# RWKV-7 style time mixing, attention with sinks, two gated feed-forward blocks

A Trainium2 kernel in raw Bass, and a series of changes to it. Each change is traced through the code, then its result is given.

The kernel works on activations as eight 128-row tiles over 1024 tokens and forms its dense products from high and low parts, with TensorE multiplying, ScalarE rounding and applying activations, VectorE doing elementwise work, and GPSIMD issuing loads and sharing additions. The time-mixing part walks eight head pairs, the middle six in a hardware loop, and each body runs four rounds of fourteen steps. A round interleaves the triangular inverse of coming chunks (`stage`/`evac`), the recurrence over the state `S` (`scan`), the preparation of the next piece (`prep`) and the output of an earlier one (`post`). Each engine runs its own part of this schedule, and counting semaphores such as `s_ready`, `ds_full`, `zw_f` and `bon_e` order every buffer and PSUM bank between them. Attention and two feed-forward blocks follow with residual additions split between VectorE and GPSIMD.

## The inputs

The reference program's inputs, by name, type and shape:

~~~text
x: float32 [1, 1024, 1024]
norm_g: float32 [2, 4, 1024]
rwkv_x_mix: float32 [1, 6, 1024]
rwkv_w_rkv: float32 [1, 3, 1024, 1024]
rwkv_w0: float32 [1, 1024]
rwkv_w1: float32 [1, 1024, 64]
rwkv_w2: float32 [1, 64, 1024]
rwkv_a0: float32 [1, 1024]
rwkv_a1: float32 [1, 1024, 64]
rwkv_a2: float32 [1, 64, 1024]
rwkv_v0: float32 [0, 1024]
rwkv_v1: float32 [0, 1024, 32]
rwkv_v2: float32 [0, 32, 1024]
rwkv_g1: float32 [1, 1024, 128]
rwkv_g2: float32 [1, 128, 1024]
rwkv_k_k: float32 [1, 1024]
rwkv_k_a: float32 [1, 1024]
rwkv_r_k: float32 [1, 16, 64]
rwkv_lnx_w: float32 [1, 1024]
rwkv_lnx_b: float32 [1, 1024]
rwkv_w_o: float32 [1, 1024, 1024]
attn_w_qkv: float32 [1, 1024, 1536]
attn_b_qkv: float32 [1, 1536]
attn_sinks: float32 [1, 16]
attn_w_o: float32 [1, 1024, 1024]
attn_b_o: float32 [1, 1024]
ffn_w_gate_up: float32 [2, 1024, 5632]
ffn_w_down: float32 [2, 2816, 1024]
~~~

## The kernel

This version passes the check below. Parts that the changes do not touch are left out, as marked.

~~~python
from contextlib import ExitStack
import numpy as np
import concourse.bass as bass
from concourse import mybir
F32 = mybir.dt.float32
F32R = mybir.dt.float32r
ALU = mybir.AluOpType
ACT = mybir.ActivationFunctionType
AX_X = mybir.AxisListType.X
LN_EXP = "natural_log_exp_and_others"
P = 128
D = 1024
T = 1024
KT = D // P
HALF = 512
D_FF = 2816
FG = D_FF // (2 * P)
HD = 64
C = 64
NHP = D // P
DECAY = float(np.exp(-0.5))
RMS_EPS = 1e-6
GN_EPS = 64e-5
SCALE = HD ** -0.5
NKV = 4
NB = T // P
LN_SHIFT = 17
N_RKV, N_LORA, N_WO = 0, 24, 27
N_F0 = N_WO + 8
N_QKV = N_F0 + 6 * FG
N_AO = N_QKV + 12
N_F1 = N_AO + 8
N_ALL = N_F1 + 6 * FG
MIX_LAST = (7, 15, 23, 24, 25)
G0, MIX, W0, A0, KK, KA, RK, LNW, LNB = 0, 64, 112, 120, 128, 136, 144, 152, 160
BQKV, BO, SINK, EPS_RMS, EPS_GN, KSH = 168, 180, 188, 204, 205, 206
NPAR = 207
def shape_constants():
# ... lines 39 to 47 left out
    rst = np.tile((np.arange(HALF) % C != 0).astype(np.float32), (P, 1))
# ... lines 49 to 69 left out
def build_program(nc, xT, wt, par, lora2, cbase, crw, cat, out):
    ctx = ExitStack()
    with ctx:
        def keep(stack, name, shape, dt=F32):
            return stack.enter_context(nc.sbuf_tensor(name, shape, dt))
        def sem(name):
            return ctx.enter_context(nc.semaphore(name))
# ... lines 77 to 87 left out
        ps = ctx.enter_context(nc.psum_tensor("ps", [P, 4, T], F32))
# ... lines 89 to 115 left out
        TT = [[keep(s_b, f"TT{a}{g}", [P, 2, 2, P]) for g in range(2)] for a in range(2)]
# ... lines 117 to 123 left out
        SA = [keep(s_b, f"SA{g}", [P, P]) for g in range(2)]
        S = keep(s_b, "S", [P, P])
        SP = keep(s_b, "SP", [P, P])
# ... lines 127 to 143 left out
        rkv_d = nc.dram_tensor("rkv_scratch", [3, NHP, P, T], F32).ap()
        x_d = nc.dram_tensor("x_scratch", [P, KT, T], F32).ap()
# ... lines 146 to 187 left out
            def __init__(self, eng, s):
                self.eng, self.s, self.n, self.r = eng, s, 0, 0
            def link(self, ins):
                self.n += 1
                ins.then_inc(self.s, 1)
                self.eng.wait_ge(self.s, self.r + self.n)
        def bank(b):
            return ps[:, b // 2, (b % 2) * HALF:(b % 2) * HALF + HALF]
        def halves():
            return [(0, HALF), (HALF, T)]
        def inv_bank(s, g):
            return (2 * s + g) % 3
# ... lines 200 to 205 left out
        def xs(kt):
            return (tmp if kt % 4 < 2 else sqb)[:, kt % 2, :]
        def wait_x(eng, n):
            eng.wait_ge(x_odd if n % 2 else x_ready, n // 2 + 1)
# ... lines 210 to 228 left out
        def _(pool):
# ... lines 230 to 233 left out
            def lo_part(b, kt):
                pool.wait_ge(xhi_ready, b + kt + 1)
                pool.tensor_tensor(xl[:, kt, :], xs(kt), xh[:, kt, :].bitcast(F32), ALU.subtract).then_inc(x_odd, 1)
            def lo_odd(b):
                for kt in range(1, KT, 2):
                    lo_part(b, kt)
# ... lines 240 to 246 left out
                def spill(i, u):
                    pool.wait_ge(o_full[u], i + 4 * j + 1)
                    pool.dma_start(rkv_d[j][2 * i + u], ost[:, u, :]).then_inc(o_dma[u], 16)
# ... lines 250 to 262 left out
            def load_piece(hp, pc, first):
                r = 2 * hp + pc
                if not first:
                    pool.wait_ge(prep_done, r)
                if pc == 0:
                    if not first:
                        pool.wait_ge(za_f, r)
                    pool.dma_start(l2[:], lora2[hp][:, 0:2, :]).then_inc(l_in, 16)
                if not first:
                    pool.wait_ge(bon_e, r)
                if not (first or (pc == 1 and type(hp) is int and hp == 0)):
                    pool.wait_ge(st_full[2], 8 * hp + 4 * pc - 4)
                cols = slice(pc * HALF, pc * HALF + HALF)
# ... lines 276 to 278 left out
            def load_g(hp, first):
                if not first:
                    pool.wait_ge(g_f, 2 * hp)
                pool.dma_start(l2g[:], lora2[hp][:, 2, :]).then_inc(lg_in, 16)
            def merge_masks(k, a, nopr):
                for g in range(2):
                    pool.wait_ge(st_evac[1], 2 * k + g + 1)
                    if not nopr:
                        pool.wait_ge(st_full[12], 2 * k + g - 1)
                    for lv in range(3):
# ... lines 289 to 291 left out
            def body(hp, first, last):
                load_piece(hp, 1, False)
                merge_masks(4 * hp + 1, 1, False)
                load_g(hp, first)
                merge_masks(4 * hp + 2, 0, False)
                if not last:
                    load_piece(hp + 1, 0, False)
                merge_masks(4 * hp + 3, 1, False)
                if not last:
                    merge_masks(4 * hp + 4, 0, False)
            load_piece(0, 0, True)
            pool.wait_ge(a_in, 16)
            merge_masks(0, 0, True)
            body(0, True, False)
            with pool.Fori(1, NHP - 1) as hp:
                body(hp, False, False)
            body(NHP - 1, False, True)
            pool.wait_ge(z_ready, 16)
            pool.wait_ge(ds_full, 16 * NHP)
            pool.wait_ge(e_ready, 2 * 32)
            pool.dma_start(x[:], xT).then_inc(x_in, 16)
            def residual_odd(i):
                for kt in range(1, KT, 2):
                    pool.wait_ge(scaled, KT * i + kt)
                    pool.tensor_tensor(x[:, kt, :], x[:, kt, :], y[:, kt, :], ALU.add).then_inc(res_odd, 1)
            def ffn_zero(i):
                pool.wait_ge(res_done, KT // 2 * (i + 1))
                pool.wait_ge(res_odd, KT // 2 * (i + 1))
                pool.memset(y[:], 0.0).then_inc(y_zero, 1)
            pool.wait_ge(x_in, 16)
            residual_odd(0)
            lo_odd(6 * KT)
            ffn_zero(0)
            residual_odd(1)
            pool.wait_ge(res_done, KT // 2 * 2)
            pool.wait_ge(res_odd, KT // 2 * 2)
            pool.dma_start(x_d, x[:]).then_inc(x_out, 16)
            lo_odd(7 * KT)
            pool.wait_ge(x_out, 16)
            pool.wait_ge(xn_ready, KT * 2)
            pool.dma_start(ca[:], cat).then_inc(a_in, 16)
            pool.memset(kd[:, :, 0:P], 0.0)
            pool.memset(vt[:, 0, :, :], 0.0).then_inc(pad_r, 1)
            for it in range(NB * NKV):
                pool.wait_ge(den_r, it + 1)
                for i in range(4):
                    p_i = sc[:, it % 3, i * 2 * P:(i + 1) * 2 * P]
                    ins = pool.tensor_scalar(p_i, p_i, st[:, it % 3, 5, i:i + 1], None, ALU.mult)
                ins.then_inc(p_n, 1)
# ... lines 341 to 348 left out
        def _(pe):
            pe.wait_ge(c_in, 32)
            def dense(n, r, slot, free, xb, count_x=False):
                pe.wait_ge(w_split, n + r + 1)
                if free is not None:
                    pe.wait_ge(mm_evac, free + r)
                for kt in range(KT):
                    if xb is not None:
                        wait_x(pe, xb + kt)
                    for j, (a, b) in enumerate(((wh, xh), (wh, xl), (wl, xh))):
# ... lines 359 to 365 left out
            def stats_y(i):
                pe.wait_ge(acc_done, (KT - 1) * (i + 1))
                for lo, hi in halves():
                    ins = pe.matmul(ps[:, 3, lo:hi], ones, rstd[:, lo:hi], start=True, stop=True)
                ins.then_inc(sum_full, 1)
# ... lines 371 to 378 left out
            def rkv(j, t, r):
                n = 8 * j + t
                if n >= 4:
                    pe.wait_ge(o_full[t % 2], (n - 4) // 2 + 1 + 2 * r)
                dense(n, 4 * r, t % 4, None, KT * j, True)
# ... lines 384 to 393 left out
            def mm(o, a, b, start, stop=True):
                return pe.matmul(o, a, b, start=start, stop=stop, skip_group_check=True)
            def stage(s, g, k, a, nopr):
                b = bank(inv_bank(s, g))
                ps_, pg, back = prior(s, g)
                if not (back and nopr):
                    pe.wait_ge(st_evac[ps_], 2 * (k - back) + pg + 1)
                cols = slice(a * 256 + g * P, a * 256 + g * P + P)
                if s < 2:
                    hh = slice(HD * s, HD * s + HD)
                    for i, L in enumerate((Bt, Kt)):
                        for j, R in enumerate((At, Rt)):
                            ins = mm(b[:, (2 * i + j) * P:(2 * i + j + 1) * P], L[hh, pcs, cols], R[hh, pcs, cols], i + j == 0)
                elif s == 2:
                    for i, src in enumerate((vin, Bt, Kt)):
                        ins = pe.transpose(b[:, i * P:(i + 1) * P], src[:, pcs, cols], ident)
                elif s == 3:
                    pe.wait_ge(dt_ready, 2 * k + g + 1)
                    for i in range(2):
                        ins = pe.transpose(b[:, i * P:(i + 1) * P], Dt[g][:, i, :], ident)
                elif s == 4:
                    pe.wait_ge(st_evac[3], 2 * k + g + 1)
                    for i in range(2):
                        mm(b[:, i * P:(i + 1) * P], Dn[g][:, i, :], Dt[g][:, i, :], i == 0)
                        ins = mm(b[:, (2 + i) * P:(3 + i) * P], Dt[g][:, i, :], Dn[g][:, i, :], False)
                elif s == 5:
                    pe.wait_ge(st_evac[4], 2 * k + g + 1)
                    pe.wait_ge(x1_ready, 2 * k + g + 1)
                    for i in range(2):
                        mm(b[:, i * P:(i + 1) * P], D2[g][:, 1, i, :], TT[a][g][:, 0, i, :], i == 0)
                        ins = mm(b[:, (2 + i) * P:(3 + i) * P], D2[g][:, 0, i, :], D2[g][:, 1, i, :], False)
                elif s == 6:
                    pe.wait_ge(st_evac[5], 2 * k + g + 1)
                    for i in range(2):
                        ins = mm(b[:, i * P:(i + 1) * P], Dn[g][:, i, :], TT[a][g][:, 0, i, :], i == 0)
                elif s == 7:
                    pe.wait_ge(st_evac[6], 2 * k + g + 1)
                    for i in range(2):
                        ins = pe.transpose(b[:, i * P:(i + 1) * P], TT[a][g][:, 0, i, :], ident)
                elif s % 2 == 0:
                    pe.wait_ge(e_ready, 2 * k + g + 1)
                    pe.wait_ge(st_evac[s - 1], 2 * k + g + 1)
                    for i in range(2):
                        ins = mm(b[:, i * P:(i + 1) * P], Et[g][:, (s - 8) // 2, i, :], TT[a][g][:, 1, i, :], i == 0)
                else:
                    pe.wait_ge(st_evac[s - 1], 2 * k + g + 1)
                    for i in range(2):
                        ins = mm(b[:, i * P:(i + 1) * P], Wm[g][:, i, :], TT[a][g][:, 0, i, :], i == 0)
                        if s < 13:
                            ins = mm(b[:, (2 + i) * P:(3 + i) * P], TT[a][g][:, 0, i, :], Wm[g][:, i, :], False)
                ins.then_inc(st_full[s], 1)
            def scan(f, hp, u, first):
                c, ph = f // 3, f % 3
                g, p = c // 2, c % 2
                a, pc = u % 2, u // 2
                n = 16 * hp + 4 * u + c
                tp = slice(C * p, C * p + C)
                base = a * 256 + g * P
                cols = slice(base + C * p, base + C * p + C)
                sc, yb = bank(B_SC), bank(B_Y)
                sm, tk = Sm[a][g], tok[a][g]
                if ph == 0:
                    if c == 0:
                        pe.wait_ge(st_evac[13], 2 * (4 * hp + u) + 2)
                        if a == 0 and not (first and pc == 0):
                            pe.wait_ge(y_sb, 2 * hp + pc)
                    pe.wait_ge(s_ready, n + 1)
                    mm(sc[tp, 0:P], At[:, pc, cols], S[:], True)
                    for i in range(2):
                        hh = slice(HD * i, HD * i + HD)
                        ins = mm(sc[tp, hh], sm[:, i, 2, tp], tk[:, 0, hh], False)
                    ins.then_inc(rhs_full, 1)
                elif ph == 1:
                    mm(yb[:, cols], S[:], Rt[:, pc, cols], c == 0 and a == 0)
                    pe.wait_ge(rhs_sbr, n + 1)
                    for i in range(2):
                        ins = mm(sc[tp, P + HD * i:P + HD * i + HD], TT[a][g][:, 0, i, tp],
                                 rhs_sb[:, HD * i:HD * i + HD], i == 0)
                    ins.then_inc(sa_full, 1)
                else:
                    pe.wait_ge(sa_sbr, n + 1)
                    mm(sc[:, 2 * P:3 * P], tk[tp, 1, :], SA[g][tp, :], True)
                    mm(sc[:, 2 * P:3 * P], tk[tp, 2, :], tk[tp, 0, :], False).then_inc(ds_full, 1)
                    if p == 1:
                        for i in range(2):
                            hh = slice(HD * i, HD * i + HD)
                            mm(yb[hh, base:base + P], SA[g][:, hh], sm[:, i, 1, :], False)
                            ins = mm(yb[hh, base:base + P], tk[:, 0, hh], sm[:, i, 3, :], False)
                        ins.then_inc(y_tile, 1)
            def is0(v, below=1):
                return type(v) is int and v < below
            def prep(e, r, hp, pc):
                cols = slice(pc * HALF, pc * HALF + HALF)
                if e == 0:
                    if not is0(r):
                        pe.wait_ge(bon_e, r)
                    pe.wait_ge(l_in, 16 * (hp + 1))
                    mm(bank(B_AUX0), l2[:, 0, :], lor[:, 0, cols], True).then_inc(zw_f, 1)
                    if not is0(r):
                        pe.wait_ge(ss_e, r)
                    if not is0(r, 3):
                        pe.wait_ge(z_r, r - 2)
                    mm(bank(B_AUX1), l2[:, 1, :], lor[:, 1, cols], True).then_inc(za_f, 1)
                elif e == 1:
                    pe.wait_ge(za_e, r + 1)
                    pe.wait_ge(ksq_r, r + 1)
                    mm(bank(B_AUX1), blk, T6, True).then_inc(ss_f, 1)
                else:
                    pe.wait_ge(rk_r, r + 1)
                    mm(bank(B_AUX0), blk, T6, True).then_inc(bon_f, 1)
            def post(e, p, hp, pc, alone):
                cols = slice(pc * HALF, pc * HALF + HALF)
                if e == 0:
                    if alone == 0:
                        pe.wait_ge(zw_e, p + 3)
                    elif alone == 1:
                        pe.wait_ge(bon_e, 16)
                    else:
                        pe.wait_ge(var_e, p)
                    pe.wait_ge(y_sb, p + 1)
                    mm(bank(B_AUX0), blk, ysb[:], True).then_inc(mean_f, 1)
                elif e == 1:
                    pe.wait_ge(ysq_r, p + 1)
                    mm(bank(B_AUX0), blk, psq, True).then_inc(var_f, 1)
                else:
                    pe.wait_ge(ss_e, p + 3 if alone == 0 else 16)
                    if not is0(p):
                        pe.wait_ge(z_r, p)
                    pe.wait_ge(lg_in, 16 * (hp + 1))
                    mm(bank(B_AUX1), l2g[:], lor[:, 2, cols], True).then_inc(g_f, 1)
            def rounds(inv, sc, busy):
                nonlocal pcs
                if inv:
                    k, u, nopr, need = inv
                    pcs = u // 2
                    pe.wait_ge(prep_done, need)
                    pe.wait_ge(bon_e, need)
                for s in range(14):
                    if inv:
                        stage(s, 0, k, u % 2, nopr)
                        stage(s, 1, k, u % 2, nopr)
                    if sc and 1 <= s <= 12:
                        scan(s - 1, *sc)
                    if busy:
                        pp, qq, alone = busy
                        if pp and s == 0:
                            prep(0, *pp)
                        if qq and s == 2:
                            post(0, *qq, alone)
                        if pp and s == 3:
                            prep(1, *pp)
                        if qq and s == 6:
                            post(1, *qq, alone)
                        if qq and s == 8:
                            post(2, *qq, alone)
                        if pp and s == 10:
                            if qq:
                                pe.wait_ge(var_e, pp[0] - 1)
                            prep(2, *pp)
            pcs = 0
            def body(hp, first, last):
                rounds((4 * hp + 1, 1, False, 2 * hp + 1), (hp, 0, first),
                       ((2 * hp + 1, hp, 1), None if first else (2 * hp - 1, hp - 1, 1), 0))
                rounds((4 * hp + 2, 2, False, 2 * hp + 2), (hp, 1, first), None)
                rounds((4 * hp + 3, 3, False, 2 * hp + 2), (hp, 2, first),
                       (None if last else (2 * hp + 2, hp + 1, 0), (2 * hp, hp, 0), 1 if last else 0))
                rounds(None if last else (4 * hp + 4, 0, False, 2 * hp + 3), (hp, 3, first), None)
            pe.wait_ge(lo_ready, 3)
            pe.wait_ge(a_in, 16)
            for e in range(3):
                prep(e, 0, 0, 0)
            rounds((0, 0, True, 1), None, None)
            body(0, True, False)
# ... lines 567 to 571 left out
            def project(n0, m0):
                for t in range(8):
                    dense(n0 + t, 0, t % 4, m0 + t - 3 if t >= 4 else None, None)
# ... lines 575 to 578 left out
            def ffn(L, n0, xb):
# ... lines 580 to 604 left out
                G = FG * L
# ... lines 606 to 627 left out
            def qkv(l):
                if l >= 2:
                    pe.wait_ge(mm_evac, 8 + l - 1)
                n = N_QKV + l
                dense(n, 0, l % 2, None, 7 * KT)
# ... lines 633 to 683 left out
            IT = NB * NKV
# ... lines 685 to 700 left out
        def _(act):
            own = Own(act, act_own)
            def w_round(n, r, after):
                act.wait_ge(w_dma[n % 2], 8 * r + 16 * (n // 2 + 1))
                if after:
                    act.wait_ge(*after)
                act.activation(wh[:, n % 2, :], wst[:, n % 2, :], ACT.Copy).then_inc(w_hi, 1)
# ... lines 708 to 716 left out
            def square_y(i, t, ready):
                act.wait_ge(*ready)
                if t >= 3:
                    act.wait_ge(acc_done, (KT - 1) * i + t - 2)
                act.activation(sqb[:, t % 2, :] if t else rstd[:], y[:, t, :], ACT.Square).then_inc(acc_sq, 1)
# ... lines 722 to 728 left out
            def x_round(b, used=None):
                for kt in range(KT):
                    act.wait_ge(xn_ready, b + kt + 1)
                    if used is not None:
                        act.wait_ge(*((x_used, (KT - 1) * (used - 1) + kt + 1) if kt < KT - 1 else (w_used, used)))
                    act.activation(xh[:, kt, :], xs(kt), ACT.Copy).then_inc(xhi_ready, 1)
# ... lines 735 to 751 left out
            def evac(s, g, k, a):
                if s not in (2, 3, 4, 7, 8, 10, 12):
                    return
                b = bank(inv_bank(s, g))
                act.wait_ge(st_full[s], 2 * k + g + 1)
                if s == 2:
                    if not (type(k) is int and k < 2):
                        act.wait_ge(y_tile, 2 * k - 3 + g)
                    dst, n = tok[a][g][:].rearrange("p a b -> p (a b)"), 3 * P
                elif s == 3:
                    dst, n = Dn[g][:].rearrange("p a b -> p (a b)"), 2 * P
                elif s == 4:
                    dst, n = D2[g][:].rearrange("p a b c -> p (a b c)"), 4 * P
                elif s == 7:
                    dst, n = TT[a][g][:, 1].rearrange("p a b -> p (a b)"), 2 * P
                else:
                    dst, n = Wm[g][:].rearrange("p a b -> p (a b)"), 2 * P
                act.activation(dst, b[:, 0:n], ACT.Copy).then_inc(st_evac[s], 1)
            def scan(f, hp, u, first):
                c, ph = f // 3, f % 3
                g, p = c // 2, c % 2
                n, k = 16 * hp + 4 * u + c, 4 * hp + u
                tp = slice(C * p, C * p + C)
                b = bank(B_SC)
                if ph == 0:
                    act.wait_ge(rhs_full, n + 1)
                    act.activation(rhs_sb[tp, :], b[tp, 0:P], ACT.Copy).then_inc(rhs_sbr, 1)
                elif ph == 1:
                    act.wait_ge(sa_full, n + 1)
                    if p == 0 and not (type(k) is int and k == 0):
                        act.wait_ge(y_tile, 2 * k + g - 1)
                    act.activation(SA[g][tp, :], b[tp, P:2 * P], ACT.Copy).then_inc(sa_sbr, 1)
            def prep(e, r, hp, pc):
                if e == 0:
                    if pc == 0:
                        act.wait_ge(pp_r, hp + 1)
                    if not (type(r) is int and r == 0):
                        act.wait_ge(prep_done, r)
                        act.wait_ge(bon_f, r)
                    act.wait_ge(zw_f, r + 1)
                    act.activation(T0, bank(B_AUX0), ACT.Sigmoid, bias=pcp[:, 0:1]).then_inc(zw_e, 1)
                    act.wait_ge(za_f, r + 1)
                    act.activation(T5, bank(B_AUX1), ACT.Sigmoid, bias=pcp[:, 1:2]).then_inc(za_e, 1)
                    act.preload_act_table_set(LN_EXP)
                    act.wait_ge(k_in, 16 * (r + 1))
                    act.activation(T6, kin[:], ACT.Square, scale=pcp[:, 2:3]).then_inc(ksq_r, 1)
                elif e == 1:
                    act.wait_ge(s_r, r + 1)
                    act.activation(T2, T1, ACT.Exp, scale=-DECAY)
                    act.activation(T3, T1, ACT.Exp, scale=DECAY)
                    act.wait_ge(sm_r, r + 1)
                    act.activation(T4, T0, ACT.Exp, scale=-DECAY).then_inc(P_r, 1)
                else:
                    act.wait_ge(ss_e, r + 1)
                    own.link(act.activation(T6, T6, ACT.Ln, scale=float(2 ** LN_SHIFT)))
                    act.activation(T6, T6, ACT.Exp, scale=-0.5, bias=pr[:, KSH:KSH + 1]).then_inc(rinv_r, 1)
            def post(e, p, hp, pc):
                if e == 0:
                    act.wait_ge(y_tile, 4 * (p + 1))
                    act.activation(ysb[:], bank(B_Y), ACT.Copy).then_inc(y_sb, 1)
                elif e == 1:
                    act.wait_ge(yc_r, p + 1)
                    act.activation(psq, ysb[:], ACT.Square).then_inc(ysq_r, 1)
                elif e == 2:
                    act.wait_ge(var_f, p + 1)
                    own.link(act.activation(psq, bank(B_AUX0), ACT.Ln, bias=pr[:, EPS_GN:EPS_GN + 1], scale=1.0 / HD))
                    act.activation(psq, psq, ACT.Exp, scale=-0.5).then_inc(var_e, 1)
                else:
                    act.wait_ge(z_r, p + 1)
                    act.activation(xh[:, hp, pc * HALF:(pc + 1) * HALF], zt, ACT.Copy).then_inc(zhi_r, 1)
            def rounds(inv, sc, busy):
                for s in range(14):
                    if busy:
                        pp, qq = busy
                        if qq and s == 0:
                            post(0, *qq)
                    if inv:
                        evac(s, 0, inv[0], inv[1] % 2)
                        evac(s, 1, inv[0], inv[1] % 2)
                    if sc and 1 <= s <= 12:
                        scan(s - 1, *sc)
                    if busy:
                        if pp and s == 0:
                            prep(0, *pp)
                        if pp and s == 2:
                            prep(1, *pp)
                        if qq and s == 4:
                            post(1, *qq)
                        if pp and s == 5:
                            prep(2, *pp)
                        if qq and s == 7:
                            post(2, *qq)
                        if qq and s == 10:
                            post(3, *qq)
            def body(hp, first, last):
                rounds((4 * hp + 1, 1), (hp, 0, first), ((2 * hp + 1, hp, 1), None if first else (2 * hp - 1, hp - 1, 1)))
                rounds((4 * hp + 2, 2), (hp, 1, first), None)
                rounds((4 * hp + 3, 3), (hp, 2, first), (None if last else (2 * hp + 2, hp + 1, 0), (2 * hp, hp, 0)))
                rounds(None if last else (4 * hp + 4, 0), (hp, 3, first), None)
            for e in range(3):
                prep(e, 0, 0, 0)
            rounds((0, 0), None, None)
            body(0, True, False)
# ... lines 855 to 875 left out
            squares(1, lambda kt: x[:, kt, :])
            root((sq_used, 2 * KT), (scaled, KT))
            x_round(6 * KT)
            def ffn(L, n0, used):
                s0 = n0 % 2
                def silu(g, i, count):
                    act.wait_ge(w_used, count)
                    if not (type(g) is int and g == 0):
                        act.wait_ge(up_mul, 2 * g + i - 1)
                    act.activation(sqb[:, i, :], ps[:, 2 * i, :], ACT.Silu).then_inc(sg_ready, 1)
                def hidden(g, i, buf):
                    act.wait_ge(up_mul, 2 * g + i + 1)
                    act.activation(hidh[:, buf, i, :], tmp[:, i, :], ACT.Copy).then_inc(hid_hi, 1)
                G = FG * L
# ... lines 890 to 923 left out
            squares(2, lambda kt: x[:, kt, :])
            root((sq_used, 3 * KT), (scaled, 2 * KT))
            x_round(7 * KT)
            def heads_in(l):
# ... lines 928 to 956 left out
            def turned(it):
                act.wait_ge(pt_f, it + 1)
                if it >= 1:
                    act.wait_ge(o_f, it)
                act.activation(pT[:].rearrange("p a b -> p (a b)"), ps[:, 2, :], ACT.Copy).then_inc(pt_r, 1)
# ... lines 962 to 966 left out
            IT = NB * NKV
# ... lines 968 to 980 left out
            squares(3, lambda kt: x[:, kt, :])
            root((sq_used, 4 * KT), (scaled, 3 * KT))
            x_round(8 * KT)
            ffn(1, N_F1, U0 + 20)
            root((sum_full, 4), None)
        @block.vector
        def _(dve):
            own = Own(dve, dve_own)
            stt = dve.scalar_tensor_tensor
            def w_lo(n, ws):
                dve.wait_ge(w_hi, n + 1)
                dve.tensor_tensor(wl[:, ws, :], wst[:, ws, :], wh[:, ws, :].bitcast(F32), ALU.subtract).then_inc(w_split, 1)
            def x_split(b, make):
                def lo(kt):
                    dve.wait_ge(xhi_ready, b + kt + 1)
                    dve.tensor_tensor(xl[:, kt, :], xs(kt), xh[:, kt, :].bitcast(F32), ALU.subtract).then_inc(x_ready, 1)
# ... lines 997 to 1003 left out
            def g_col(c, kt):
                return pr[:, c + kt:c + kt + 1]
            def normed(gc):
                def make(kt):
                    return stt(out=xs(kt), in0=x[:, kt, :], scalar=g_col(gc, kt), in1=rstd[:], op0=ALU.mult, op1=ALU.mult)
                return make
# ... lines 1010 to 1014 left out
            def residual(i, gc, ready):
# ... lines 1016 to 1018 left out
                for j in range(KT // 2):
                    for kt in (2 * j + 1, 2 * j):
                        stt(out=y[:, kt, :], in0=y[:, kt, :], scalar=g_col(gc, kt), in1=rstd[:], op0=ALU.mult, op1=ALU.mult).then_inc(scaled, 1)
                    dve.wait_ge(scaled, KT * i + 2 * j + 2)
                    dve.tensor_tensor(x[:, 2 * j, :], x[:, 2 * j, :], y[:, 2 * j, :], ALU.add).then_inc(res_done, 1)
            w_lo(0, 0)
# ... lines 1025 to 1050 left out
            def evac(s, g, k, a):
                b = bank(inv_bank(s, g))
                tt0 = TT[a][g][:, 0].rearrange("p a b -> p (a b)")
                if s < 2:
                    dve.wait_ge(st_full[s], 2 * k + g + 1)
                    if s == 0 and not (type(k) is int and k < 2):
                        dve.wait_ge(y_tile, 2 * k - 3 + g)
                    dve.tensor_tensor(Sm[a][g][:, s].rearrange("p (i j) c -> p i (j c)", i=2),
                                      b.rearrange("p (i c) -> p i c", i=2),
                                      m_si.unsqueeze(1).to_broadcast([P, 2, 2 * P]), ALU.mult).then_inc(st_evac[s], 1)
                    if s == 1:
                        dve.wait_ge(st_evac[0], 2 * k + g + 1)
                        dve.wait_ge(st_evac[1], 2 * k + g + 1)
                        dve.tensor_tensor(Dt[g][:], Sm[a][g][:, :, 0, :], mu8.unsqueeze(1).to_broadcast([P, 2, P]),
                                          ALU.mult).then_inc(dt_ready, 1)
                        dve.wait_ge(dt_ready, 2 * k + g + 1)
                        dve.tensor_tensor(TT[a][g][:, 0], Dt[g][:], ident.unsqueeze(1).to_broadcast([P, 2, P]),
                                          ALU.add).then_inc(x1_ready, 1)
                elif s == 5:
                    dve.wait_ge(st_full[5], 2 * k + g + 1)
                    dve.tensor_tensor(tt0, tt0, b[:, 0:2 * P], ALU.add)
                    dve.tensor_copy(Dn[g][:].rearrange("p a b -> p (a b)"), b[:, 2 * P:4 * P]).then_inc(st_evac[5], 1)
                elif s in (6, 13):
                    dve.wait_ge(st_full[s], 2 * k + g + 1)
                    dve.tensor_tensor(tt0, tt0, b[:, 0:2 * P], ALU.add).then_inc(st_evac[s], 1)
                elif s in (9, 11):
                    dve.wait_ge(st_full[s], 2 * k + g + 1)
                    tt = TT[a][g][:].rearrange("p a b c -> p (a b c)")
                    dve.tensor_tensor(tt, tt, b, ALU.add).then_inc(st_evac[s], 1)
            def scan(f, hp, u, first):
                c, ph = f // 3, f % 3
                a, pc = u % 2, u // 2
                n = 16 * hp + 4 * u + c
                pe_col = pend[:, pc, 4 * a + c:4 * a + c + 1]
                if ph == 0:
                    if u == 0 and c == 0:
                        if not first:
                            dve.wait_ge(ds_full, 16 * hp)
                            dve.memset(S[:], 0.0).then_inc(s_ready, 1)
                        else:
                            dve.memset(rhs_sb[:], 0.0)
                            dve.memset(S[:], 0.0).then_inc(s_ready, 1)
                    dve.wait_ge(s_ready, n + 1)
                    dve.tensor_scalar(SP[:], S[:], pe_col, None, ALU.mult).then_inc(sp_ready, 1)
                elif ph == 2 and not (u == 3 and c == 3):
                    dve.wait_ge(ds_full, n + 1)
                    dve.wait_ge(sp_ready, n + 1)
                    b = bank(B_SC)
                    for i in range(2):
                        hh = slice(HD * i, HD * i + HD)
                        ins = stt(out=S[hh, hh], in0=b[hh, 2 * P + HD * i:2 * P + HD * i + HD], scalar=pe_col[hh, :], in1=SP[hh, hh],
                                  op0=ALU.mult, op1=ALU.add)
                    ins.then_inc(s_ready, 1)
            def prep(e, r, hp, pc, after):
                if e == 0:
                    if pc == 0:
                        src = pr[:, W0:W0 + 40].rearrange("p (v h) -> p v h", h=NHP)[:, :, hp:hp + 1] if type(hp) is int else \
                            pr[:, W0:W0 + 40].rearrange("p (v h) -> p v h", h=NHP)[:, :, bass.ds(hp, 1)]
                        own.link(dve.tensor_copy(pcp[:, 0:5].unsqueeze(2), src))
                        dve.tensor_scalar(pcp[:, 5:6], pcp[:, 3:4], -1.0, 1.0, ALU.mult, ALU.add).then_inc(pp_r, 1)
                elif e == 1:
                    dve.wait_ge(zw_e, r + 1)
                    dve.tensor_tensor_scan(T1, rst, T0, 0.0, ALU.mult, ALU.add).then_inc(s_r, 1)
                    dve.wait_ge(s_r, r + 1)
                    dve.tensor_tensor(T0, T1, T0, ALU.subtract).then_inc(sm_r, 1)
                elif e == 2:
                    dve.wait_ge(ss_f, r + 1)
                    dve.tensor_scalar(T6, bank(B_AUX1), 1e-24, None, ALU.max).then_inc(ss_e, 1)
                elif e == 3:
                    dve.wait_ge(P_r, r + 1)
                    dve.wait_ge(rinv_r, r + 1)
                    dve.wait_ge(r_in, 16 * (r + 1))
                    dve.wait_ge(za_e, r + 1)
                    if after is not None:
                        dve.wait_ge(y_tile, after)
                    own.link(stt(out=T7, in0=kin[:], scalar=pcp[:, 2:3], in1=T6, op0=ALU.mult, op1=ALU.mult))
                    stt(out=At[:, pc, :], in0=T7, scalar=-1.0, in1=T4, op0=ALU.mult, op1=ALU.mult)
                    own.link(dve.tensor_tensor(T7, T7, T5, ALU.mult))
                    dve.tensor_tensor(Bt[:, pc, :], T7, T3, ALU.mult)
                    own.link(dve.tensor_scalar(T5, T5, pcp[:, 3:4], pcp[:, 5:6], ALU.mult, ALU.add))
                    own.link(dve.tensor_tensor(T5, T5, kin[:], ALU.mult))
                    dve.tensor_tensor(Kt[:, pc, :], T5, T3, ALU.mult)
                    dve.tensor_tensor(Rt[:, pc, :], rin[:], T2, ALU.mult)
                    stt(out=T6, in0=rin[:], scalar=pcp[:, 4:5], in1=T5, op0=ALU.mult, op1=ALU.mult).then_inc(rk_r, 1)
                    dve.tensor_copy(pend[:, pc, :], T2.rearrange("p (n c) -> p n c", c=C)[:, :, C - 1]).then_inc(prep_done, 1)
                else:
                    dve.wait_ge(bon_f, r + 1)
                    dve.wait_ge(v_in[pc], 16 * (hp + 1))
                    dve.tensor_tensor(bon[:, pc, :], bank(B_AUX0), vin[:, pc, :], ALU.mult).then_inc(bon_e, 1)
            def post(e, p, hp, pc):
                if e == 0:
                    if pc == 0:
                        src = pr[:, LNW:LNW + 16].rearrange("p (v h) -> p v h", h=NHP)
                        src = src[:, :, hp:hp + 1] if type(hp) is int else src[:, :, bass.ds(hp, 1)]
                        dve.tensor_copy(pcq[:].unsqueeze(2), src).then_inc(pq_r, 1)
                    dve.wait_ge(mean_f, p + 1)
                    stt(out=ysb[:], in0=bank(B_AUX0), scalar=-1.0 / HD, in1=ysb[:], op0=ALU.mult, op1=ALU.add).then_inc(yc_r, 1)
                elif e == 1:
                    dve.wait_ge(var_e, p + 1)
                    dve.wait_ge(g_f, p + 1)
                    dve.wait_ge(pq_r, hp + 1)
                    own.link(stt(out=zt, in0=ysb[:], scalar=pcq[:, 0:1], in1=psq, op0=ALU.mult, op1=ALU.mult))
                    own.link(stt(out=zt, in0=zt, scalar=pcq[:, 1:2], in1=bon[:, pc, :], op0=ALU.add, op1=ALU.add))
                    dve.tensor_tensor(zt, zt, bank(B_AUX1), ALU.mult).then_inc(z_r, 1)
                else:
                    dve.wait_ge(zhi_r, p + 1)
                    cols = slice(pc * HALF, pc * HALF + HALF)
                    dve.tensor_tensor(xl[:, hp, cols], zt, xh[:, hp, cols].bitcast(F32), ALU.subtract).then_inc(z_ready, 1)
            def rounds(inv, sc, busy):
                for s in range(14):
                    if inv:
                        evac(s, 0, inv[0], inv[1] % 2)
                        evac(s, 1, inv[0], inv[1] % 2)
                    if sc and 1 <= s <= 12:
                        scan(s - 1, *sc)
                    if busy:
                        pp, qq = busy
                        if pp and s == 0:
                            prep(0, *pp)
                        if pp and s == 1:
                            prep(1, *pp)
                        if qq and s == 2:
                            post(0, *qq)
                        if pp and s == 4:
                            prep(2, *pp)
                        if pp and s == 6:
                            prep(3, *pp)
                        if qq and s == 9:
                            post(1, *qq)
                        if pp and s == 11:
                            prep(4, *pp)
                        if qq and s == 12:
                            post(2, *qq)
            own.n = own.r = 0
            dve.wait_ge(a_in, 16)
            dve.wait_ge(lo_ready, 3)
            for e in range(5):
                prep(e, 0, 0, 0, None)
            rounds((0, 0), None, None)
            def body(hp, first, last):
                rounds((4 * hp + 1, 1), (hp, 0, first),
                       ((2 * hp + 1, hp, 1, None if first else 8 * hp), None if first else (2 * hp - 1, hp - 1, 1)))
                rounds((4 * hp + 2, 2), (hp, 1, first), None)
                rounds((4 * hp + 3, 3), (hp, 2, first),
                       (None if last else (2 * hp + 2, hp + 1, 0, 8 * hp + 4), (2 * hp, hp, 0)))
                rounds(None if last else (4 * hp + 4, 0), (hp, 3, first), None)
            body(0, True, False)
            n = own.n
            per = 13
            with dve.Fori(1, NHP - 1) as hp:
                own.r = per * hp - per
                body(hp, False, False)
            assert own.n == n + per, own.n - n
            own.n, own.r = n + per * (NHP - 2), 0
            body(NHP - 1, False, True)
# ... lines 1206 to 1214 left out
            def ffn(L, n0):
                s0 = n0 % 2
                G = FG * L
                def hidden(g, i):
                    dve.wait_ge(sg_ready, 2 * g + i + 1)
                    dve.wait_ge(w_used, used(g, i))
                    dve.tensor_tensor(tmp[:, i, :], sqb[:, i, :], ps[:, 2 * i + 1, :], ALU.mult).then_inc(up_mul, 1)
                def hidden_lo(g, i, buf):
                    dve.wait_ge(hid_hi, 2 * g + i + 1)
                    dve.tensor_tensor(hidl[:, buf, i, :], tmp[:, i, :], hidh[:, buf, i, :].bitcast(F32),
                                      ALU.subtract).then_inc(hid_ready, 1)
                def used(g, i):
                    return (N_F0 if L == 0 else N_F0 + 4 * FG + 20) + 4 * (g - G) + 2 * i + 2
                def add(g, m):
                    dve.wait_ge(dn_full, 8 * g + m + 1)
                    dve.tensor_tensor(y[:, m, :], y[:, m, :], ps[:, m % 4, :], ALU.add).then_inc(dn_evac, 1)
# ... lines 1231 to 1314 left out
            IT = NB * NKV
# ... lines 1316 to 1337 left out
    def tiles(w):
        k, n = w.shape
        return w.reshape(k // P, P, n // P, P).transpose(2, 1, 0, 3).reshape(n // P, P, -1)
    def wide(w):
        return np.concatenate([w, np.zeros((w.shape[0], P - w.shape[1]), w.dtype)], 1)
# ... lines 1343 to 1357 left out
    def cols(v):
        return v.reshape(-1, P).T
# ... lines 1360 to 1367 left out
    def tall(w):
        w = np.concatenate([w, np.zeros((P - w.shape[0], D), w.dtype)], 0)
        return w.reshape(P, NHP, P).transpose(1, 0, 2)
# ... lines 1371 to 1374 left out
def kernel(**inputs):
# ... lines 1376 to 1380 left out
    aps = [nc.dram_tensor(n, arrays[n].shape, F32, kind="ExternalInput").ap() for n in names]
    out = nc.dram_tensor("out", [P, KT, T], F32, kind="ExternalOutput").ap()
# ... lines 1383 to 1387 left out
~~~

## The check

Each version is built for the chip and then run in the instruction-level simulator with its race detector on. The run must end, and the outputs must be finite and agree with the reference within bounds. A version can fail by a data race (a PSUM bank conflict among them), a semaphore race, a deadlock, NaN or inf, wrong values, a read of memory that it has not written, or a refusal by the build. The simulator fills memory that was never written with NaN and refuses most reads of bytes that still belong to an earlier tile.

## Change 1, to the kernel above

~~~diff
--- before.py
+++ after.py
@@ -529,15 +529,15 @@
                     pe.wait_ge(prep_done, need)
                     pe.wait_ge(bon_e, need)
                 for s in range(14):
+                    if busy and busy[0] and s == 0:
+                        prep(0, *busy[0])
                     if inv:
                         stage(s, 0, k, u % 2, nopr)
                         stage(s, 1, k, u % 2, nopr)
-                    if sc and 1 <= s <= 12:
-                        scan(s - 1, *sc)
+                    if sc and s >= 2:
+                        scan(s - 2, *sc)
                     if busy:
                         pp, qq, alone = busy
-                        if pp and s == 0:
-                            prep(0, *pp)
                         if qq and s == 2:
                             post(0, *qq, alone)
                         if pp and s == 3:
@@ -828,8 +828,8 @@
                     if inv:
                         evac(s, 0, inv[0], inv[1] % 2)
                         evac(s, 1, inv[0], inv[1] % 2)
-                    if sc and 1 <= s <= 12:
-                        scan(s - 1, *sc)
+                    if sc and s >= 2:
+                        scan(s - 2, *sc)
                     if busy:
                         if pp and s == 0:
                             prep(0, *pp)
@@ -1077,19 +1077,18 @@
                     dve.wait_ge(st_full[s], 2 * k + g + 1)
                     tt = TT[a][g][:].rearrange("p a b c -> p (a b c)")
                     dve.tensor_tensor(tt, tt, b, ALU.add).then_inc(st_evac[s], 1)
+            def reset(hp, first):
+                if first:
+                    dve.memset(rhs_sb[:], 0.0)
+                else:
+                    dve.wait_ge(ds_full, 16 * hp)
+                dve.memset(S[:], 0.0).then_inc(s_ready, 1)
             def scan(f, hp, u, first):
                 c, ph = f // 3, f % 3
                 a, pc = u % 2, u // 2
                 n = 16 * hp + 4 * u + c
                 pe_col = pend[:, pc, 4 * a + c:4 * a + c + 1]
                 if ph == 0:
-                    if u == 0 and c == 0:
-                        if not first:
-                            dve.wait_ge(ds_full, 16 * hp)
-                            dve.memset(S[:], 0.0).then_inc(s_ready, 1)
-                        else:
-                            dve.memset(rhs_sb[:], 0.0)
-                            dve.memset(S[:], 0.0).then_inc(s_ready, 1)
                     dve.wait_ge(s_ready, n + 1)
                     dve.tensor_scalar(SP[:], S[:], pe_col, None, ALU.mult).then_inc(sp_ready, 1)
                 elif ph == 2 and not (u == 3 and c == 3):
@@ -1127,8 +1126,10 @@
                     stt(out=At[:, pc, :], in0=T7, scalar=-1.0, in1=T4, op0=ALU.mult, op1=ALU.mult)
                     own.link(dve.tensor_tensor(T7, T7, T5, ALU.mult))
                     dve.tensor_tensor(Bt[:, pc, :], T7, T3, ALU.mult)
+                elif e == 4:
                     own.link(dve.tensor_scalar(T5, T5, pcp[:, 3:4], pcp[:, 5:6], ALU.mult, ALU.add))
                     own.link(dve.tensor_tensor(T5, T5, kin[:], ALU.mult))
+                elif e == 5:
                     dve.tensor_tensor(Kt[:, pc, :], T5, T3, ALU.mult)
                     dve.tensor_tensor(Rt[:, pc, :], rin[:], T2, ALU.mult)
                     stt(out=T6, in0=rin[:], scalar=pcp[:, 4:5], in1=T5, op0=ALU.mult, op1=ALU.mult).then_inc(rk_r, 1)
@@ -1157,34 +1158,36 @@
                     cols = slice(pc * HALF, pc * HALF + HALF)
                     dve.tensor_tensor(xl[:, hp, cols], zt, xh[:, hp, cols].bitcast(F32), ALU.subtract).then_inc(z_ready, 1)
             def rounds(inv, sc, busy):
+                if sc and sc[1] == 0:
+                    reset(sc[0], sc[2])
                 for s in range(14):
+                    if busy and busy[0] and s == 0:
+                        prep(0, *busy[0])
                     if inv:
                         evac(s, 0, inv[0], inv[1] % 2)
                         evac(s, 1, inv[0], inv[1] % 2)
-                    if sc and 1 <= s <= 12:
-                        scan(s - 1, *sc)
+                    if sc and s >= 2:
+                        scan(s - 2, *sc)
                     if busy:
                         pp, qq = busy
-                        if pp and s == 0:
-                            prep(0, *pp)
                         if pp and s == 1:
                             prep(1, *pp)
                         if qq and s == 2:
                             post(0, *qq)
                         if pp and s == 4:
                             prep(2, *pp)
-                        if pp and s == 6:
-                            prep(3, *pp)
+                        if pp and 6 <= s <= 8:
+                            prep(s - 3, *pp)
                         if qq and s == 9:
                             post(1, *qq)
                         if pp and s == 11:
-                            prep(4, *pp)
+                            prep(6, *pp)
                         if qq and s == 12:
                             post(2, *qq)
             own.n = own.r = 0
             dve.wait_ge(a_in, 16)
             dve.wait_ge(lo_ready, 3)
-            for e in range(5):
+            for e in range(7):
                 prep(e, 0, 0, 0, None)
             rounds((0, 0), None, None)
             def body(hp, first, last):
~~~

The change shifts scan calls one stage later, issues TensorE and VectorE prep(0) before stage work, moves the zeroing of S into reset at round start, and splits VectorE prep step 3 across three stages. Two things are to be checked: whether reset overwrites S only after all readers of its old value, and whether the split steps deliver T5, T6, rk_r and prep_done before their consumers need them.

`S` has three readers. On TensorE, `mm(sc[tp, 0:P], At[:, pc, cols], S[:], True)` and the `yb` product stand before the product that raises `ds_full`. Matmuls complete in program order, by the Trainium skill's TensorE page, so `dve.wait_ge(ds_full, 16 * hp)` covers both. The third reader is VectorE's `dve.tensor_scalar(SP[:], S[:], pe_col, None, ALU.mult)`, which raises `sp_ready`. The wait on that count sits under `elif ph == 2 and not (u == 3 and c == 3):`, so it is skipped for chunk 15.

At hp = 1, `reset` waits for `ds_full` 16. TensorE got there through `s_ready`, `rhs_sbr`, `sa_sbr` and, of VectorE's evacuations, `st_evac[11]`, raised ahead of the scan step of s = 11, and none of these follows chunk 15's read into `SP`. The kernel's memset stood behind `evac(1, ...)` with its wait on VectorE's own `dt_ready`; `reset` stands ahead of every `evac` of its round. The check wants a wait or an explicit drain even between two VectorE instructions like these, so the memset of `S` races with that read.

The split itself holds. Both `T5` rewrites keep `own.link`, `rk_r` is raised with `T6` at s = 8 and awaited at TensorE's s = 10, and `prep_done` stays last in step 5.

Verdict: it fails with a data race.

Result: the version failed with a data race.

~~~text
RaceCondition: Single-core race (core 0)
WRITE(S) without proper synchronization with prior op READ(S) which is DVE instruction #310, but this WRITE is only synchronized with DVE instructions through #309.
Prior Instruction I-13544 : DVE TensorScalarPtr wait:S[state_ready]>=16 out=[dt.float32@SP_set:[[128, 128], [1, 128]]] in=[dt.float32@S_set:[[128, 128], [1, 128]], dt.float32@pend_set+15:[[16, 128], [1, 1]]] op0=AluOpType.mult reverse0=False op1=AluOpType.bypass reverse1=False apply_transpose=False is_tensor_scalar_addr=False is_scalar_tensor_tensor=False is_tensor_tensor_scan=False negate_second_output=False  update:S[state_decayed]++1
Current Instruction I-13557 : DVE Memset wait:S[chunk_done]>=R[DVE_tmp_13554] out=[dt.float32@S_set:[[128, 128], [1, 128]]] mode=Const constant=0  update:S[state_ready]++1
~~~

## Change 2, to the kernel above

~~~diff
--- before.py
+++ after.py
@@ -312,7 +312,7 @@
             pool.dma_start(x[:], xT).then_inc(x_in, 16)
             def residual_odd(i):
                 for kt in range(1, KT, 2):
-                    pool.wait_ge(scaled, KT * i + kt)
+                    pool.wait_ge(scaled, KT * i + kt + (1 if kt == KT - 1 else 2))
                     pool.tensor_tensor(x[:, kt, :], x[:, kt, :], y[:, kt, :], ALU.add).then_inc(res_odd, 1)
             def ffn_zero(i):
                 pool.wait_ge(res_done, KT // 2 * (i + 1))
~~~

The change raises the count of scaled that residual_odd on GPSIMD awaits, by one for the last odd kt and by two for the others. Two things are to be checked: whether VectorE can reach every new count of scaled without depending on the res_odd increment being held back, and whether each count implies that y[:, kt, :] is already scaled when GPSIMD reads it.

VectorE's `residual` runs j = 0 to 3 and scales tile 2j + 1 and then tile 2j, each with `.then_inc(scaled, 1)`, so one call adds 8. GPSIMD's new counts for kt = 1, 3, 5, 7 are `KT * i` plus 3, 5, 7 and 8. The largest equals the call's total. Inside that loop VectorE waits only for `dve.wait_ge(scaled, KT * i + 2 * j + 2)`, its own count, and then adds an even tile into `x`. Every count of a call is reached with no increment of `res_odd` from that same call. GPSIMD still raises `res_odd` four times per call, so the wait for `KT // 2 * (i + 1)` in `ffn_zero` is met.

Within a pair the odd tile is scaled first, so `y[:, kt, :]` belongs to increment `KT * i + kt`. The new counts lie 2, 2, 2 and 1 above that. VectorE's queue is a strict FIFO, as the Trainium skill's PSUM page states, so a higher count includes the earlier scaling. The extra increments belong to other tiles of `y`, which this addition does not read. The clearing `pool.memset(y[:], 0.0)` stays behind `res_odd`, so each addition reads scaled data.

Verdict: it passes the check.

Result: the version passed the check.

## Change 3, to the kernel above

~~~diff
--- before.py
+++ after.py
@@ -529,15 +529,15 @@
                     pe.wait_ge(prep_done, need)
                     pe.wait_ge(bon_e, need)
                 for s in range(14):
+                    if busy and busy[0] and s == 0:
+                        prep(0, *busy[0])
                     if inv:
                         stage(s, 0, k, u % 2, nopr)
                         stage(s, 1, k, u % 2, nopr)
-                    if sc and 1 <= s <= 12:
-                        scan(s - 1, *sc)
+                    if sc and s >= 2:
+                        scan(s - 2, *sc)
                     if busy:
                         pp, qq, alone = busy
-                        if pp and s == 0:
-                            prep(0, *pp)
                         if qq and s == 2:
                             post(0, *qq, alone)
                         if pp and s == 3:
@@ -828,8 +828,8 @@
                     if inv:
                         evac(s, 0, inv[0], inv[1] % 2)
                         evac(s, 1, inv[0], inv[1] % 2)
-                    if sc and 1 <= s <= 12:
-                        scan(s - 1, *sc)
+                    if sc and s >= 2:
+                        scan(s - 2, *sc)
                     if busy:
                         if pp and s == 0:
                             prep(0, *pp)
@@ -1077,6 +1077,13 @@
                     dve.wait_ge(st_full[s], 2 * k + g + 1)
                     tt = TT[a][g][:].rearrange("p a b c -> p (a b c)")
                     dve.tensor_tensor(tt, tt, b, ALU.add).then_inc(st_evac[s], 1)
+            def reset(hp, first):
+                if first:
+                    dve.memset(rhs_sb[:], 0.0)
+                else:
+                    dve.wait_ge(ds_full, 16 * hp)
+                    dve.wait_ge(sp_ready, 16 * hp)
+                dve.memset(S[:], 0.0).then_inc(s_ready, 1)
             def scan(f, hp, u, first):
                 c, ph = f // 3, f % 3
                 a, pc = u % 2, u // 2
@@ -1157,34 +1164,36 @@
                     cols = slice(pc * HALF, pc * HALF + HALF)
                     dve.tensor_tensor(xl[:, hp, cols], zt, xh[:, hp, cols].bitcast(F32), ALU.subtract).then_inc(z_ready, 1)
             def rounds(inv, sc, busy):
+                if sc and sc[1] == 0:
+                    reset(sc[0], sc[2])
                 for s in range(14):
+                    if busy and busy[0] and s == 0:
+                        prep(0, *busy[0])
                     if inv:
                         evac(s, 0, inv[0], inv[1] % 2)
                         evac(s, 1, inv[0], inv[1] % 2)
-                    if sc and 1 <= s <= 12:
-                        scan(s - 1, *sc)
+                    if sc and s >= 2:
+                        scan(s - 2, *sc)
                     if busy:
                         pp, qq = busy
-                        if pp and s == 0:
-                            prep(0, *pp)
                         if pp and s == 1:
                             prep(1, *pp)
                         if qq and s == 2:
                             post(0, *qq)
                         if pp and s == 4:
                             prep(2, *pp)
-                        if pp and s == 6:
-                            prep(3, *pp)
+                        if pp and 6 <= s <= 8:
+                            prep(s - 3, *pp)
                         if qq and s == 9:
                             post(1, *qq)
                         if pp and s == 11:
-                            prep(4, *pp)
+                            prep(6, *pp)
                         if qq and s == 12:
                             post(2, *qq)
             own.n = own.r = 0
             dve.wait_ge(a_in, 16)
             dve.wait_ge(lo_ready, 3)
-            for e in range(5):
+            for e in range(7):
                 prep(e, 0, 0, 0, None)
             rounds((0, 0), None, None)
             def body(hp, first, last):
~~~

The change shifts scan calls one stage later, issues TensorE and VectorE prep(0) before stage work, adds reset with a call at round start, and makes VectorE call prep with steps 0 to 6. Two things are to be checked: whether s_ready reaches n + 1 only once S holds the state for chunk n, and whether steps 4 to 6 raise bon_e exactly once per piece.

`reset` clears `S` and raises `s_ready` at the start of a round with u = 0. `scan` keeps its own branch `if u == 0 and c == 0:`, which clears `S` and raises `s_ready` again. For the first head pair the count is 2 before chunk 0's update, so chunk 1's wait for n + 1 = 2 passes on a cleared state. That is a fault, but it needs a round that carries `sc`, and the first such round lies in `body(0, True, False)`.

VectorE's `prep` has branches for e = 0 to 3 and a bare `else:` that computes `bon`; the diff leaves them so. Ahead of every round, `for e in range(7):` therefore takes the `else:` at e = 4, 5 and 6. All three wait for `bon_f` 1 and `v_in[0]` 16, and all three write `bon[:, 0, :]`. No wait on `bon_e` stands between them on VectorE, so the second write is unordered against the first: a data race.

The values are equal, so that clash alone breaks only the check's rule. The counts are wrong as well: `bon_e` stands at 3 after piece 0, and TensorE's `pe.wait_ge(bon_e, need)` with need 2 no longer proves piece 1's `bon`.

Verdict: it fails with a data race.

Result: the version failed with a data race.

~~~text
RaceCondition: Single-core race (core 0)
WRITE(bon) without proper synchronization with prior op WRITE(bon) which is DVE instruction #128, but this WRITE is only synchronized with DVE instructions through #126.
Prior Instruction I-13177 : DVE TensorTensor wait:S[v_loaded0]>=16 out=[dt.float32@bon_set:[[1024, 128], [1, 512]]] in=[dt.float32@ps_set+2560:[[4096, 128], [1, 512]], dt.float32@vin_set:[[1024, 128], [1, 512]]] op=AluOpType.mult  update:S[bonus_read]++1
Current Instruction I-13180 : DVE TensorTensor wait:S[v_loaded0]>=16 out=[dt.float32@bon_set:[[1024, 128], [1, 512]]] in=[dt.float32@ps_set+2560:[[4096, 128], [1, 512]], dt.float32@vin_set:[[1024, 128], [1, 512]]] op=AluOpType.mult  update:S[bonus_read]++1
~~~

## Change 4, to the kernel above

This one passes the check and is taken as given; later changes start from it.

~~~diff
--- before.py
+++ after.py
@@ -1077,6 +1077,13 @@
                     dve.wait_ge(st_full[s], 2 * k + g + 1)
                     tt = TT[a][g][:].rearrange("p a b c -> p (a b c)")
                     dve.tensor_tensor(tt, tt, b, ALU.add).then_inc(st_evac[s], 1)
+            def reset(hp, first):
+                if first:
+                    dve.memset(rhs_sb[:], 0.0)
+                else:
+                    dve.wait_ge(ds_full, 16 * hp)
+                    dve.wait_ge(sp_ready, 16 * hp)
+                dve.memset(S[:], 0.0).then_inc(s_ready, 1)
             def scan(f, hp, u, first):
                 c, ph = f // 3, f % 3
                 a, pc = u % 2, u // 2
~~~

## Change 5, on top of change 4

~~~diff
--- before.py
+++ after.py
@@ -529,15 +529,15 @@
                     pe.wait_ge(prep_done, need)
                     pe.wait_ge(bon_e, need)
                 for s in range(14):
+                    if busy and busy[0] and s == 0:
+                        prep(0, *busy[0])
                     if inv:
                         stage(s, 0, k, u % 2, nopr)
                         stage(s, 1, k, u % 2, nopr)
-                    if sc and 1 <= s <= 12:
-                        scan(s - 1, *sc)
+                    if sc and s >= 2:
+                        scan(s - 2, *sc)
                     if busy:
                         pp, qq, alone = busy
-                        if pp and s == 0:
-                            prep(0, *pp)
                         if qq and s == 2:
                             post(0, *qq, alone)
                         if pp and s == 3:
@@ -828,8 +828,8 @@
                     if inv:
                         evac(s, 0, inv[0], inv[1] % 2)
                         evac(s, 1, inv[0], inv[1] % 2)
-                    if sc and 1 <= s <= 12:
-                        scan(s - 1, *sc)
+                    if sc and s >= 2:
+                        scan(s - 2, *sc)
                     if busy:
                         if pp and s == 0:
                             prep(0, *pp)
@@ -1134,8 +1134,10 @@
                     stt(out=At[:, pc, :], in0=T7, scalar=-1.0, in1=T4, op0=ALU.mult, op1=ALU.mult)
                     own.link(dve.tensor_tensor(T7, T7, T5, ALU.mult))
                     dve.tensor_tensor(Bt[:, pc, :], T7, T3, ALU.mult)
+                elif e == 4:
                     own.link(dve.tensor_scalar(T5, T5, pcp[:, 3:4], pcp[:, 5:6], ALU.mult, ALU.add))
                     own.link(dve.tensor_tensor(T5, T5, kin[:], ALU.mult))
+                elif e == 5:
                     dve.tensor_tensor(Kt[:, pc, :], T5, T3, ALU.mult)
                     dve.tensor_tensor(Rt[:, pc, :], rin[:], T2, ALU.mult)
                     stt(out=T6, in0=rin[:], scalar=pcp[:, 4:5], in1=T5, op0=ALU.mult, op1=ALU.mult).then_inc(rk_r, 1)
@@ -1164,34 +1166,36 @@
                     cols = slice(pc * HALF, pc * HALF + HALF)
                     dve.tensor_tensor(xl[:, hp, cols], zt, xh[:, hp, cols].bitcast(F32), ALU.subtract).then_inc(z_ready, 1)
             def rounds(inv, sc, busy):
+                if sc and sc[1] == 0:
+                    reset(sc[0], sc[2])
                 for s in range(14):
+                    if busy and busy[0] and s == 0:
+                        prep(0, *busy[0])
                     if inv:
                         evac(s, 0, inv[0], inv[1] % 2)
                         evac(s, 1, inv[0], inv[1] % 2)
-                    if sc and 1 <= s <= 12:
-                        scan(s - 1, *sc)
+                    if sc and s >= 2:
+                        scan(s - 2, *sc)
                     if busy:
                         pp, qq = busy
-                        if pp and s == 0:
-                            prep(0, *pp)
                         if pp and s == 1:
                             prep(1, *pp)
                         if qq and s == 2:
                             post(0, *qq)
                         if pp and s == 4:
                             prep(2, *pp)
-                        if pp and s == 6:
-                            prep(3, *pp)
+                        if pp and 6 <= s <= 8:
+                            prep(s - 3, *pp)
                         if qq and s == 9:
                             post(1, *qq)
                         if pp and s == 11:
-                            prep(4, *pp)
+                            prep(6, *pp)
                         if qq and s == 12:
                             post(2, *qq)
             own.n = own.r = 0
             dve.wait_ge(a_in, 16)
             dve.wait_ge(lo_ready, 3)
-            for e in range(5):
+            for e in range(7):
                 prep(e, 0, 0, 0, None)
             rounds((0, 0), None, None)
             def body(hp, first, last):
~~~

The change calls reset at round start, shifts scan calls one stage later, issues TensorE and VectorE prep(0) before stage work, and splits VectorE prep step 3 into steps 3 to 5, with bon computed in step 6. Two things are to be checked: whether the split steps keep T5, T6 and prep_done correctly ordered, and whether s_ready reaches n + 1 only once S holds chunk n's state.

Step 3 reads `T6` and `T5` in instructions held by `own.link`, so step 4 rewrites `T5` after them, again with two links. Step 5 writes `Kt`, `Rt` and `T6`, raises `rk_r` at s = 8 for TensorE's s = 10, and ends with `prep_done`. The split keeps its order.

`reset` is now called, yet `scan` still holds `if u == 0 and c == 0:` with its own clearing. In round one of `body(0, True, False)`, `reset` brings `s_ready` to 1. TensorE's first scan step passes its wait for n + 1 = 1 and raises `rhs_full`, ScalarE copies the product into `rhs_sb`, and after `pe.wait_ge(rhs_sbr, n + 1)` TensorE reads `rhs_sb`. VectorE reaches `scan` at s = 2 and issues `dve.memset(rhs_sb[:], 0.0)` a second time. Its last waits on TensorE are for `st_full[1]`, from before that scan, so nothing orders the memset against the read. On a chip zeros could replace chunk 0's right-hand side.

The memset of `S` one line lower lifts `s_ready` to 2, and chunk 1 could then start on a cleared state. That second fault stands behind the `rhs_sb` write, so the data race on `rhs_sb` is met first.

Verdict: it fails with a data race.

Result: the version failed with a data race.

~~~text
RaceCondition: Single-core race (core 0)
WRITE(rhs_sb) without proper synchronization with prior op READ(rhs_sb) which is PE instruction #1431, but this WRITE is only synchronized with PE instructions through #1416.
Prior Instruction I-2134 :  PE Matmult wait:S[rhs_copied]>=1 out=[dt.float32@ps_set+1664:[[4096, 64], [1, 64]]] in=[dt.float32@rhs_sb_set:[[128, 128], [1, 64]], dt.float32@TT00_set:[[512, 128], [1, 64]]] start_tensor_calc=True stop_tensor_calc=True tile_size=(128, 64) tile_position=(0, 0) 
Current Instruction I-13242 : DVE Memset out=[dt.float32@rhs_sb_set:[[128, 128], [1, 128]]] mode=Const constant=0 
~~~
